# A change to a kernel

A Trainium2 kernel in raw Bass for eight cores. Each change is traced through the code before it is run; then its result is given, and at the end why.

## The inputs

From the reference program:

~~~python
D_MODEL = 2048
BATCH = 1
SEQ = 512
DEPTH = 1
D_RNN = 2048
RNN_BLOCKS = 16
RNN_BLOCK = D_RNN // RNN_BLOCKS
RNN_CONV = 4
LRU_C = 8.0
D_CONV = 2048
CONF_WIDTH = 31
MEM_LEN = 256
XA_HEADS = 4
XA_HEAD_DIM = D_MODEL // XA_HEADS
N_KEYS = 128
N_EXPERTS = N_KEYS * N_KEYS
PEER_HEADS = 8
PEER_KEY_DIM = 128
PEER_HALF = PEER_KEY_DIM // 2
PEER_TOPK = 16
PEER_HK = PEER_HEADS * PEER_TOPK
PEER_TOKEN_BLOCK = 128
DN_ALPHA = (2 * DEPTH) ** 0.25
DN_BETA = (8 * DEPTH) ** -0.25
LN_EPS = 1e-5
IN_WIDTH = 2 * D_RNN + 2 * D_CONV + 2 * D_MODEL
IN_SPLITS = (D_RNN, 2 * D_RNN, 2 * D_RNN + D_CONV, 2 * D_RNN + 2 * D_CONV, 2 * D_RNN + 2 * D_CONV + D_MODEL)
kernel_name = 'hybrid_rglru_conformer_peer_deepnorm'
~~~

The reference program's inputs, by name, type and shape, before any split over the cores:

~~~text
x: float32 [1, 512, 2048]
mem: float32 [1, 256, 2048]
w_in: float32 [1, 2048, 12288]
b_in: float32 [1, 12288]
rnn_conv_w: float32 [1, 4, 2048]
rnn_conv_b: float32 [1, 2048]
rnn_w_a: float32 [1, 16, 128, 128]
rnn_b_a: float32 [1, 2048]
rnn_w_x: float32 [1, 16, 128, 128]
rnn_b_x: float32 [1, 2048]
rnn_lambda: float32 [1, 2048]
w_rnn_out: float32 [1, 2048, 2048]
conf_dw_w: float32 [1, 31, 2048]
conf_dw_b: float32 [1, 2048]
conf_ln_g: float32 [1, 2048]
conf_ln_b: float32 [1, 2048]
w_conf_out: float32 [1, 2048, 2048]
b_conf_out: float32 [1, 2048]
w_mix_out: float32 [1, 2048, 2048]
ln1_g: float32 [1, 2048]
ln1_b: float32 [1, 2048]
xa_w_q: float32 [1, 2048, 2048]
xa_w_k: float32 [1, 2048, 2048]
xa_w_v: float32 [1, 2048, 2048]
xa_w_o: float32 [1, 2048, 2048]
ln2_g: float32 [1, 2048]
ln2_b: float32 [1, 2048]
peer_w_q: float32 [1, 2048, 1024]
peer_sub_keys: float32 [1, 2, 128, 64]
peer_u: float32 [1, 16384, 2048]
peer_v: float32 [1, 16384, 2048]
ln3_g: float32 [1, 2048]
ln3_b: float32 [1, 2048]
~~~

## The kernel

This version passes the check below. Parts that the changes do not touch are left out, as marked.

~~~python
from contextlib import ExitStack
import concourse.bass as bass
from concourse import mybir
F32 = mybir.dt.float32
F32R = mybir.dt.float32r
U32 = mybir.dt.uint32
ACT = mybir.ActivationFunctionType
ALU = mybir.AluOpType
AX_X = mybir.AxisListType.X
CORES = 8
P = 128
D = 2048
HALF = D // 2
SEQ = 512
OWN = SEQ // CORES
KC = D // P
HK = KC // 2
BANK = 512
M = 256
RNN_K, CONF_K = 4, 31
WIN = 96
HALO = WIN - OWN
HEADS, HD = 4, 512
HC = HD // P
PH, NK, TOPK, PKH = 8, 128, 16, 64
# ... lines 26 to 28 left out
GELU_C = 0.7978845608028654
GELU_A = 0.044715
COLS = {}
# ... lines 32 to 34 left out
    COLS[_name] = _n
    _n += _w
NCOLS = _n
IDENT, PAIRS, ONES, DIAG, STACK = range(5)
ROWS = ("b_cg", "b_ca", "b_grnn", "b_gconf", "b_out")
LN_ROWS = ("g1", "be1", "g2", "be2", "g3", "be3")
NLN = len(LN_ROWS)
SLOTS_ALL = 13
PARTS = PHH
QUADS = OWN // PARTS
QUAD = P // PARTS
# ... lines 46 to 53 stand in the diff
class Count:
    def __init__(self, sem, known):
        self.sem, self.known, self.values = sem, known, {}
    def mark(self, name):
        assert name not in self.values, name
        self.values[name] = len(self.values) + 1
        return 1
# ... lines 61 to 77 stand in the diff
LATER = [(n, k) for n in ("mix", "q") for k in range(KC)] + [("k", c) for c in HEAD_CHUNKS]
LATER += [(n, k) for n in ("v", "xo", "pq") for k in range(HK if n == "pq" else KC)]
def load_order():
    order = []
    for q, t in enumerate(FIRST):
        order += [("xw", q), t]
    order += [("xr", 0)]
    for c, tiles in enumerate(SLOTS):
        for i, t in enumerate(tiles):
            order.append(t)
# ... lines 88 to 90 left out
def program(nc, dram, known):
    top = ExitStack()
    counts = {}
    with top:
        def sb(name, shape, dt=F32, ctx=top):
            return ctx.enter_context(nc.sbuf_tensor(name, shape, dt))
        def sem(name):
            return top.enter_context(nc.semaphore(name))
        def count(name):
            counts[name] = Count(sem(name), known.get(name) if known else None)
            return counts[name]
        psum = top.enter_context(nc.psum_tensor("psum", [P, 8, BANK], F32))
        def pair(p):
            return psum[:, 2 * p:2 * p + 2, :].rearrange("p b n -> p (b n)")
        consts = sb("consts", [P, 5 * P])
        square = [consts[:, k * P:(k + 1) * P] for k in range(5)]
        vec = sb("vec", [P, NCOLS])
# ... lines 108 to 114 left out
        xres = sb("residual", [P, HALF])
        cwin = sb("conf_window", [P, KC * WIN])
        hown = sb("h_own", [P, HALF])
        actx = ExitStack()
        xc = sb("lru_conv", [P, SEQ], ctx=actx)
        r1 = {i: sb(f"conv{i}", [P, HALF], ctx=actx) for i in range(4)}
        xp = sb("lru_padded", [P, RNN_K - 1 + SEQ], ctx=actx)
        la, ix, av, tv, sq = (sb(f"lru_{n}", [P, SEQ], ctx=actx) for n in ("la", "ix", "a", "tanh", "root"))
        gw = sb("lru_gates", [P, 2 * GATES], ctx=actx)
        mask = sb("mask", [P, SEQ], ctx=actx)
# ... lines 125 to 160 left out
        t1, t2, gfm = tm
        sp = [cst[:, k * KC:(k + 1) * KC] for k in range(8)]
        *cst_sum, conf_mean, conf_sd = (cstat[:, k * OWN:(k + 1) * OWN] for k in range(4))
        cwq, keys = cwin[:, 0:HALF], cwin[:, HALF:HALF + 2 * NK]
        qk_tm = [t1, hown]
        cand, eq, junk = cwq, hown, [t1, t2]
# ... lines 167 to 175 stand in the diff
        def slots_of(name, k=0):
            v = vec[:, COLS[name] + k * KC:COLS[name] + (k + 1) * KC]
            return v.unsqueeze(2).to_broadcast([P, KC, OWN])
        def by_slot(v):
            return v.rearrange("p (s t) -> p s t", t=OWN)
        V, A, E, G = count("vector_done"), count("scalar_done"), count("tensor_done"), count("pool_done")
        tile_used = count("tile_used")
# ... lines 183 to 187 left out
        row_in = {n: sem(f"in_{n}") for n in ("b_cg0", "b_cg1", "b_ca0", "b_ca1") + ROWS[2:]}
# ... lines 189 to 192 left out
        before = {}
# ... lines 194 to 200 left out
        def tile(t):
            return ring[place[t]]
# ... lines 203 to 207 left out
        def load_row(eng, name, dst):
            if name[:-1] in row_names:
                src = dram["rows"][ROWS.index(name[:-1])]
                k = int(name[-1])
                for n, start, w in ((OWN, 0, BANK), (HALO, BANK, M)):
                    for b in range(P // n):
                        part = src[k * HALF + b * w:k * HALF + (b + 1) * w]
                        eng.dma_start(dst[b * n:(b + 1) * n, start:start + w], part.unsqueeze(0).to_broadcast([n, w]))\
                           .then_inc(row_in[name], 16)
                return
            src = dram["rows"][ROWS.index(name)]
            for k in range(2):
                eng.dma_start(dst[k * OWN:(k + 1) * OWN, :],
                              src[k * HALF:(k + 1) * HALF].unsqueeze(0).to_broadcast([OWN, HALF]))\
                   .then_inc(row_in[name], 16)
        with nc.Block() as block:
            @block.sync
            def _(sp):
                def load(t):
                    if t[0] == "xw":
                        sp.dma_start(x[:, t[1] * D:(t[1] + 1) * D], dram["xw"][t[1]]).then_inc(x_in[t[1]], 16)
                        return
                    if before[t] is not None:
                        sp.wait_ge(tile_used.sem, tile_used.at(before[t]))
                    n = dram[t[0]].shape[-1]
                    sp.dma_start(tile(t)[:, 0:n], dram[t[0]][t[1]]).then_inc(loaded[place[t]], 16)
                def load_gates(c):
                    i = c // GATE_PAIR
                    if i > 1:
                        sp.wait_ge(E.sem, E.at(f"gates{c - GATE_PAIR - 1}"))
                    sp.dma_start(gw[:, (i % 2) * GATES:(i % 2 + 1) * GATES], dram["gates_w"][i]).then_inc(gw_in[i % 2], 16)
                for t in order_a:
                    if t[0] == "xr" and t[1] % GATE_PAIR == 1 and t[1] > GATE_PAIR:
                        load_gates(t[1] - 1)
                    load(t)
                    if t == ("xr", 0):
                        sp.dma_start(vec[:, :], dram["vecs"]).then_inc(vec_in, 16)
                        sp.dma_start(mask[:, :], dram["mask"].to_broadcast([P, SEQ])).then_inc(mask_in, 16)
                        sp.dma_start(consts[:, :], dram["consts"]).then_inc(const_in, 16)
                        load_gates(0)
                        load_gates(GATE_PAIR)
                    if t == ("rnn", KC - 1):
                        sp.wait_ge(tile_used.sem, tile_used.at(("xr", KC - 1)))
                        sp.dma_start(mem[:, :].rearrange("p (m n) -> p m n", m=2),
                                     dram["mem"].rearrange("(m p) n -> p m n", p=P)).then_inc(mem_in, 16)
# ... lines 253 to 260 stand in the diff
                        sp.dma_start(keys, dram["keys"]).then_inc(keys_in, 16)
                sp.wait_ge(A.sem, A.at("x2_hi"))
                sp.wait_ge(V.sem, V.at("x2_lo"))
                for part, src in enumerate((x2_hi, x2_lo)):
                    for k in range(2):
                        sp.dma_start(x_rows[part * OWN:(part + 1) * OWN, k * HALF:(k + 1) * HALF].bitcast(F32),
                                     src[k * OWN:(k + 1) * OWN, :].bitcast(F32)).then_inc(rows_moved, 16)
                for b in range(2):
                    sp.wait_ge(V.sem, V.at(f"ln3_x{b}"))
                    sp.dma_start(dram["out"][:, b * BANK:(b + 1) * BANK], xres[:, b * BANK:(b + 1) * BANK])\
                      .then_inc(out_sent, 16)
                sp.wait_ge(out_sent, 32)
            @block.gpsimd
# ... lines 274 to 293 stand in the diff
                for g in range(PARTS):
                    pool.memset(wide_e[g][:, :], 0.0).then_inc(G.sem, G.mark(f"wide_e{g}"))
                    pool.memset(wide_g[g][:, :], 0.0).then_inc(G.sem, G.mark(f"wide_g{g}"))
                pool.iota(iota_u[:, :], [[1, TOPK]], base=0, channel_multiplier=0).then_inc(G.sem, G.mark("iota"))
                for g in range(2 * OWN):
                    if g < OWN and g % QUADS == 0:
                        pool.wait_ge(V.sem, V.at(f"rows{g // QUADS}"))
                    if g < SLOTS_ALL:
                        pool.wait_ge(tile_used.sem, tile_used.at(last[g]))
                    else:
                        old = g - SLOTS_ALL
                        if old < OWN:
                            pool.wait_ge(V.sem, V.at(f"dot{old}_1"))
# ... lines 307 to 313 left out
            def _(pe):
                def square_tile(p, lhs, t, first, last, w=HALF):
# ... lines 316 to 321 left out
                    ins.then_inc(tile_used.sem, tile_used.mark(t))
                def window_tile(t):
# ... lines 324 to 335 left out
                    ins.then_inc(tile_used.sem, tile_used.mark(t))
                def transposes(name, src, p, halves_of=None):
                    for j in range(HK):
                        if halves_of and j % 4 == 0:
                            pe.wait_ge(V.sem, V.at(f"{halves_of}{j // 4}"))
                        ins = pe.transpose(psum[:, 2 * p + j // 4, (j % 4) * P:(j % 4 + 1) * P],
                                           src[:, j * P:(j + 1) * P], square[IDENT])
# ... lines 343 to 354 stand in the diff
                    pe.wait_ge(gw_in[c // GATE_PAIR % 2], 16 * (c // GATE_PAIR // 2 + 1))
                    pe.wait_ge(V.sem, V.at(f"conv{c}_{RNN_K - 1}"))
                    if c:
                        pe.wait_ge(A.sem, A.at(f"thi{c - 1}"))
                    for j in range(2):
                        start = (c % (2 * GATE_PAIR)) * 2 * P + j * P
                        ins = pe.matmul(psum[:, 2 + j, :], gw[:, start:start + P], xc[:, :], start=True, stop=True)
                    ins.then_inc(E.sem, E.mark(f"gates{c}"))
                def window_transposes(k):
                    pe.wait_ge(V.sem, V.at(f"c{k}"))
                    for to, start, matrix in ((win_own["cg"], 0, IDENT), (win_halo["cg"], BANK, DIAG)):
                        for j in range(to.shape[-1] // P):
                            ins = pe.matmul(to[:, j * P:(j + 1) * P], t2[:, start + j * P:start + (j + 1) * P],
                                            square[matrix], start=True, stop=True)
                    ins.then_inc(E.sem, E.mark(f"T_c{k}"))
                def conf_stat(i):
                    pe.wait_ge(V.sem, V.at(f"conf_sum{i}"))
                    pe.matmul(psum[:, 4 + i, 0:OWN], square[ONES], cst_sum[i], start=True, stop=True)\
                      .then_inc(E.sem, E.mark(f"conf_stat{i}"))
                def lru_out(k):
                    pe.wait_ge(V.sem, V.at("gconf"))
                    pe.wait_ge(V.sem, V.at("r_first" if k < HK else f"own{k}"))
                    square_tile(3, hown[:, at(k)], ("rnn", k), k == 0, k == KC - 1)
                for q, t in enumerate(FIRST):
                    pe.wait_ge(x_in[q], 16)
# ... lines 380 to 398 stand in the diff
                        if n in ("cg0", "ca0", "ca1"):
                            window_tile(t)
                        elif n == "cg1":
                            pe.wait_ge(A.sem, A.at("cwin0_1"))
                            window_tile(t)
                        elif n == "cfo":
                            pe.wait_ge(V.sem, V.at("conf_out"))
                            square_tile(2, r1[0][:, at(k)], t, k == 0, k == KC - 1)
                        elif n == "rnn":
                            lru_out(k)
                        else:
                            if n != "gr":
# ... lines 411 to 419 stand in the diff
                transposes("merged", t1, 2)
                pe.wait_ge(A.sem, A.at("merged_fm"))
                pe.wait_ge(V.sem, V.at("merged_fm"))
                def norm_row(n, i, p):
                    pe.wait_ge(ln_in, 32)
                    row = 2 * (n - 1) + i
                    for b in range(2):
                        ins = pe.matmul(psum[:, 2 * (p + i) + b, :], row_pick[:, row * P:(row + 1) * P],
# ... lines 428 to 436 left out
                for k in range(KC):
                    square_tile(3, t2[:, at(k)], ("mix", k), k == 0, k == KC - 1)
                    if k in (5, 7, 9, 11):
                        i = (k - 5) // 2
                        if i >= 2:
                            done = V if i % 2 else A
                            pe.wait_ge(done.sem, done.at(f"mem_t{i - 2}"))
# ... lines 444 to 607 left out
                pe.wait_ge(V.sem, V.at(f"dot{OWN - 1}_1"))
# ... lines 609 to 624 left out
            def _(act):
                def window_tanh(k):
                    act.wait_ge(V.sem, V.at(f"cg{k}"))
                    act.activation(t1[:, 0:BANK + M], t1[:, 0:BANK + M], ACT.Tanh, scale=0.5)\
                       .then_inc(A.sem, A.mark(f"th_c{k}"))
                def window_in(k):
                    act.wait_ge(E.sem, E.at(f"T_c{k}"))
                    for i, (n, src, w) in enumerate(((OWN, win_own["cg"], BANK), (HALO, win_halo["cg"], M))):
                        to = HALO if n == OWN else 0
                        win = cwin[:, :].rearrange("p (b j h t) -> p b j h t", b=P // n, h=2, t=WIN)
                        act.activation(win[:, :, :, k, to:to + n],
                                       src.rearrange("p (j b t) -> p b j t", b=P // n, t=n),
                                       ACT.Copy, scale=0.5).then_inc(A.sem, A.mark(f"cwin{k}_{i}"))
                def lru_first(c):
                    act.wait_ge(V.sem, V.at(f"xp{c}"))
                    if c:
                        act.wait_ge(V.sem, V.at(f"ix{c - 1}"))
                    act.activation(xc[:, :], xp[:, 0:SEQ], ACT.Identity, scale=col("rnn_w", c),
                                   bias=col("rnn_b", c)).then_inc(A.sem, A.mark(f"conv{c}_0"))
                def lru_second(c):
                    act.wait_ge(E.sem, E.at(f"gates{c}"))
                    if c:
                        act.wait_ge(V.sem, V.at(f"own{c - 1}"))
                    act.activation(la[:, :], psum[:, 2, :], ACT.Tanh, bias=half_b[:, c:c + 1], scale=0.5)\
                       .then_inc(A.sem, A.mark(f"thr{c}"))
                    act.activation(ix[:, :], psum[:, 3, :], ACT.Tanh, bias=half_b[:, KC + c:KC + c + 1], scale=0.5)\
                       .then_inc(A.sem, A.mark(f"thi{c}"))
                    act.wait_ge(V.sem, V.at(f"la{c}"))
                    act.activation(tv[:, :], la[:, :], ACT.Tanh, scale=decay[:, c:c + 1])\
                       .then_inc(A.sem, A.mark(f"tanh{c}"))
                    act.activation(sq[:, :], la[:, :], ACT.Exp, scale=decay[:, KC + c:KC + c + 1])\
                       .then_inc(A.sem, A.mark(f"a2{c}"))
                    act.activation(av[:, :], la[:, :], ACT.Exp, scale=decay[:, c:c + 1])\
                       .then_inc(A.sem, A.mark(f"a{c}"))
                    act.wait_ge(V.sem, V.at(f"m2{c}"))
                    act.activation(sq[:, :], sq[:, :], ACT.Sqrt, scale=-1.0).then_inc(A.sem, A.mark(f"root{c}"))
                def first_bank(name, dst, p, scale=1.0):
                    act.activation(dst[:, 0:BANK], psum[:, 2 * p, :], ACT.Copy, scale=scale)\
                       .then_inc(A.sem, A.mark(name))
                act.wait_ge(V.sem, V.at("sp_abs"))
                act.activation(sp[0], sp[1], ACT.Exp, scale=-1.0).then_inc(A.sem, A.mark("sp_exp"))
                act.wait_ge(V.sem, V.at("sp_w"))
# ... lines 667 to 708 stand in the diff
                           .then_inc(A.sem, A.mark("conf_sd"))
# ... lines 710 to 716 stand in the diff
                    act.wait_ge(V.sem, V.at(f"{name}_mean"))
                    act.activation(scratch, z, ACT.Square, bias=stat[:, 2:3], accum_out=stat[:, 1:2])\
                       .then_inc(A.sem, A.mark(f"{name}_sum1"))
# ... lines 720 to 722 left out
                for i in (0, 2):
                    act.wait_ge(E.sem, E.at(f"T_mem{i}"))
                    act.activation(mem_t[:, i * 4 * M:(i + 1) * 4 * M], pair(0), ACT.Copy)\
# ... lines 726 to 728 left out
                act.wait_ge(tile_used.sem, tile_used.at(("mix", KC - 1)))
                first_bank("x1_fm", t2, 0)
                act.wait_ge(tile_used.sem, tile_used.at(("q", KC - 1)))
# ... lines 732 to 734 left out
                def keys_out(j):
                    act.wait_ge(tile_used.sem, tile_used.at(("k", HEAD_CHUNKS[j * HC + HC - 1])))
# ... lines 737 to 752 left out
                def p_mem_in(g):
                    act.wait_ge(E.sem, E.at(f"pm{g}_0"))
                    act.activation(pm_t[:, g * D:g * D + HALF], pair(1), ACT.Copy).then_inc(A.sem, A.mark(f"pm{g}_0"))
# ... lines 756 to 768 left out
                act.wait_ge(tile_used.sem, tile_used.at(("v", HK - 1)))
# ... lines 770 to 774 left out
                act.wait_ge(tile_used.sem, tile_used.at(("xo", KC - 1)))
                first_bank("x2_fm", t2, 0)
                act.activation(x2_hi[:, :], xres[:, :], ACT.Copy).then_inc(A.sem, A.mark("x2_hi"))
# ... lines 778 to 780 left out
                act.wait_ge(tile_used.sem, tile_used.at(("pq", HK - 1)))
                act.activation(t1[:, P:BANK], psum[:, 3, P:], ACT.Copy).then_inc(A.sem, A.mark("pq_tm_others"))
# ... lines 783 to 788 left out
                for i in range(PARTS):
                    act.wait_ge(V.sem, V.at(f"arg{i}"))
                    g = slice(i * QUADS, (i + 1) * QUADS)
                    act.activation(poly[:, g], poly[:, g], ACT.Tanh, scale=GELU_C).then_inc(A.sem, A.mark(f"gelu{i}"))
                act.wait_ge(A.sem, A.at("root_table2"))
                act.activation(stat[:, 7:8], eps[:, :], ACT.Sqrt).then_inc(A.sem, A.mark("root_table3"))
                norm("ln3", 2, xres[:, :], t1[:, :])
            @block.vector
            def _(dve):
                def own(ins, name):
                    ins.then_inc(V.sem, V.mark(name))
                    dve.wait_ge(V.sem, V.at(name))
                def window_gate(k):
                    for n in ("b_cg", "b_ca"):
                        dve.wait_ge(row_in[f"{n}{k}"], 16 * (P // OWN + P // HALO))
# ... lines 804 to 810 stand in the diff
                           .then_inc(V.sem, V.mark(f"{n}{k}"))
                    dve.wait_ge(V.sem, V.at(f"ca{k}"))
                    dve.wait_ge(A.sem, A.at(f"th_c{k}"))
                    dve.scalar_tensor_tensor(t2[:, 0:BANK + M], t1[:, 0:BANK + M], 1.0, t2[:, 0:BANK + M], ALU.add, ALU.mult)\
                       .then_inc(V.sem, V.mark(f"c{k}"))
                def lru_first(c):
                    dve.wait_ge(tile_used.sem, tile_used.at(("xr", c)))
                    if c:
# ... lines 819 to 825 stand in the diff
                        if k == 1:
                            dve.wait_ge(V.sem, V.at(f"xp{c}"))
                            dve.wait_ge(A.sem, A.at(f"conv{c}_0"))
                        else:
                            dve.wait_ge(V.sem, V.at(f"conv{c}_{k - 1}"))
# ... lines 831 to 860 stand in the diff
                    if c < HK:
                        dve.tensor_copy(hown[:, at(c)], la[:, SEQ - OWN:]).then_inc(V.sem, V.mark(f"own{c}"))
                    else:
                        dve.scalar_tensor_tensor(hown[:, at(c)], la[:, SEQ - OWN:], 0.5, gfm[:, at(c)], ALU.mult, ALU.mult)\
                           .then_inc(V.sem, V.mark(f"own{c}"))
                def spread_t(v):
                    return v.unsqueeze(1).to_broadcast([P, KC, OWN])
                def second_bank(name, dst, p, scale=None):
                    if scale is None:
# ... lines 870 to 888 left out
                own(dve.tensor_tensor(lw, lw, a4, ALU.add), "sp_9")
                dve.tensor_scalar(decay[:, 0:KC], lw, -4.0, None, ALU.mult).then_inc(V.sem, V.mark("decay0"))
                dve.tensor_scalar(decay[:, KC:], lw, -8.0, None, ALU.mult).then_inc(V.sem, V.mark("decay1"))
# ... lines 892 to 954 stand in the diff
                        b = by_slot(r1[0][:, :])
# ... lines 956 to 961 stand in the diff
                dve.wait_ge(tile_used.sem, tile_used.at(("cfo", KC - 1)))
                dve.wait_ge(row_in["b_out"], 32)
                own(dve.scalar_tensor_tensor(cwq, pair(2), 0.5, cwq, ALU.mult, ALU.add), "y_conf")
# ... lines 965 to 971 stand in the diff
                dve.wait_ge(V.sem, V.at("gated_conf"))
                dve.tensor_tensor(t1[:, :], t1[:, :], cwq, ALU.add).then_inc(V.sem, V.mark("merged"))
                dve.wait_ge(E.sem, E.at("T_merged"))
                second_bank("merged_fm", t2, 2, 0.5)
                def norm(name, bank, rows_at):
# ... lines 977 to 986 left out
                    for b in range(2):
                        part = slice(b * BANK, (b + 1) * BANK)
# ... lines 989 to 993 left out
                for i in (1, 3):
                    dve.wait_ge(E.sem, E.at(f"T_mem{i}"))
                    dve.tensor_copy(mem_t[:, i * 4 * M:(i + 1) * 4 * M], pair(1)).then_inc(V.sem, V.mark(f"mem_t{i}"))
                dve.wait_ge(tile_used.sem, tile_used.at(("mix", KC - 1)))
# ... lines 998 to 1002 left out
                dve.wait_ge(tile_used.sem, tile_used.at(("q", KC - 1)))
# ... lines 1004 to 1006 left out
                def keys_out(j):
                    dve.wait_ge(tile_used.sem, tile_used.at(("k", HEAD_CHUNKS[j * HC + HC - 1])))
# ... lines 1009 to 1024 left out
                def p_mem_in(g):
                    dve.wait_ge(E.sem, E.at(f"pm{g}_1"))
                    dve.tensor_copy(pm_t[:, g * D + HALF:(g + 1) * D], pair(2)).then_inc(V.sem, V.mark(f"pm{g}_1"))
# ... lines 1028 to 1071 left out
                def pick_experts(g):
                    dve.wait_ge(E.sem, E.at(f"key_scores{g}"))
                    own16, place16 = s16[g], i16u[g]
                    first, second = (own16[:, k * TOPK:(k + 1) * TOPK] for k in range(2))
# ... lines 1076 to 1109 left out
                    part = slice(g * QUADS, (g + 1) * QUADS)
# ... lines 1111 to 1123 left out
                for t in range(OWN):
# ... lines 1125 to 1140 left out
                    if t % QUADS == QUADS - 1:
# ... lines 1142 to 1152 left out
                        for k in range(PARTS):
                            start, step = i * QUADS * OWN + k, OWN + PARTS
                            part = slice(k * QUAD, (k + 1) * QUAD)
# ... lines 1156 to 1162 left out
def kernel(**inputs):
# ... lines 1164 to 1179 left out
    def by_slot(v):
        return v.reshape(-1, 2, HK, P).transpose(3, 0, 2, 1).reshape(P, -1)
    w_xr, w_gr, w_ca, w_cg, w_grnn, w_gconf = (a["w_in"][0][:, i * D:(i + 1) * D] for i in range(6))
    b_xr, b_gr, b_ca, b_cg, b_grnn, b_gconf = (a["b_in"][0][i * D:(i + 1) * D] for i in range(6))
# ... lines 1184 to 1212 left out
    for n in range(CORES):
        window = x[n * OWN:n * OWN + SEQ]
# ... lines 1215 to 1222 left out
        own = window[-OWN:].reshape(OWN, 2, HALF).transpose(1, 0, 2).reshape(P, HALF)
# ... lines 1224 to 1226 left out
    def build(known):
        nc = bacc.Bacc("TRN2", target_bir_lowering=False, num_devices=CORES)
        dram = {n: nc.dram_tensor(f"d_{n}", v.shape, F32, kind="ExternalInput").ap() for n, v in maps[0].items()}
        dram["out"] = nc.dram_tensor("out", (P, HALF), F32, kind="ExternalOutput").ap()
        return nc, program(nc, dram, known)
    _, known = build(None)
    nc, _ = build(known)
# ... lines 1234 to 1236 left out
~~~

## The check

Each version is built for the chip and then run in the instruction-level simulator with its race detector on. The run must end, and the outputs must be finite and agree with the reference within bounds. A version can fail by a data race, a semaphore race, a deadlock, NaN or inf, wrong values, a read of memory that it has not written, or a refusal by the build. The simulator fills memory that was never written with NaN and refuses most reads of bytes that still belong to an earlier tile. The race detector takes semaphore waits and drains, with what follows from them, as order. Queue order serves between TensorE's matmuls and transposes, except in the row-tile case below; on another engine it does not order a compute instruction's write after an earlier compute instruction's read, whatever the distance. It also counts as data races, when nothing orders them, two engines on one PSUM bank and 32-partition quadrant, reads included; two matmuls from different row tiles of one tiling mode into one bank and quadrant; and two Pool instructions in which different Q7 cores both read or both write the same 16 partitions, the cores being counted from each operand's start partition. A wait on an engine's compute instruction covers its earlier compute instructions. Most reads of SBUF or PSUM bytes last written under another tensor's name are refused, padding included.

## Change 1, to the kernel above

~~~diff
--- before.py
+++ after.py
@@ -46,8 +46,8 @@
 GATE_PAIR = 2
 GATES = GATE_PAIR * 2 * P
 EARLY_DOTS = 8
-POOL_TAPS = 18
-TAP_SLOTS = {7: range(0, 4), 8: range(4, 7), 9: range(7, 10), 10: range(10, CONF_K - POOL_TAPS)}
+TAPS = [(h, k) for h in range(2) for k in range(CONF_K)]
+TAP_SLOTS = dict(zip(range(3, 11), (8, 8, 6, 9, 6, 8, 8, 9)))
 def at(c):
     start = (c % HK) * P + (c // HK) * OWN
     return slice(start, start + OWN)
@@ -61,17 +61,13 @@
     def at(self, name):
         return self.known[name] if self.known else 1
 def mixer_order():
-    window = [(n, k) for n in ("cg0", "ca0", "cg1", "ca1") for k in range(HK)]
-    others = [(n, k) for n in ("gr", "grnn", "gconf", "cfo", "rnn") for k in range(KC)]
-    early, cfo = 10, others.index(("cfo", 0))
-    others = others[:cfo] + others[cfo + KC:cfo + KC + early] + others[cfo:cfo + KC] + others[cfo + KC + early:]
-    first, window = window[:4], window[4:]
-    slots = []
-    for n_window, n_other in zip([4, 4, 4] + [4] * 4 + [0] * 9, [2, 2, 3, 3, 3, 3, 3, 6, 7, 6, 5, 5, 7, 7, 7, 6]):
-        tiles = [others[:n_other], window[:n_window]]
-        slots.append(tiles[1] + tiles[0] if len(slots) == 6 else tiles[0] + tiles[1])
-        others, window = others[n_other:], window[n_window:]
-    return first, slots, others
+    names = ("cg0", "ca0"), ("cg1", "ca1"), ("gr", "grnn", "gconf", "rnn", "cfo")
+    window0, window1, squares = ([(n, k) for n in part for k in range(KC if part is names[2] else HK)] for part in names)
+    gr, grnn, gconf, rnn, cfo = (squares[i * KC:(i + 1) * KC] for i in range(5))
+    early, late = rnn[:KC - 4], rnn[KC - 4:]
+    slots = [window0[4:10], window0[10:], gr[:4] + window1[:3], window1[3:10], window1[10:] + gr[4:5], gr[5:12], gr[12:],
+             grnn[:7], grnn[7:], gconf[:HK], gconf[HK:], early[:6], early[6:11], early[11:] + cfo[:4], cfo[4:10], cfo[10:]]
+    return window0[:4], slots, late
 FIRST, SLOTS, REST = mixer_order()
 HEAD_ORDER = (0, 2, 1, 3)
 HEAD_CHUNKS = [hd * HC + k for hd in HEAD_ORDER for k in range(HC)]
@@ -167,9 +163,7 @@
         pq_fm = gfm
         win_own = {"cg": psum[:, 4, :], "ca": psum[:, 5, :]}
         win_halo = {"cg": psum[:, 1, 0:M], "ca": psum[:, 1, M:2 * M]}
-        SECOND_BANK = 9
-        def xr_bank(c):
-            return psum[:, c % 2 if c >= SECOND_BANK else 0, :]
+        xr_bank = psum[:, 0, :]
         KEY_BANKS = (0, 1, 6, 0)
         def col(name, k=0):
             return vec[:, COLS[name] + k:COLS[name] + k + 1]
@@ -253,8 +247,8 @@
                         sp.dma_start(ln_rows[:, :], dram["ln_rows"]).then_inc(ln_in, 16)
                         sp.dma_start(row_pick[:, :], dram["ln_row_pick"]).then_inc(ln_in, 16)
                     if t == ("ca0", 0):
-                        load_row(sp, "b_cg0", r1[0])
-                        load_row(sp, "b_ca0", r1[1])
+                        load_row(sp, "b_cg0", r1[2])
+                        load_row(sp, "b_ca0", r1[3])
                 for t in order_b:
                     load(t)
                     if t == ("pq", 0):
@@ -274,20 +268,6 @@
             def _(pool):
                 pool.memset(eps[:, :], EPS).then_inc(G.sem, G.mark("eps"))
                 pool.memset(xp[:, 0:RNN_K - 1], 0.0).then_inc(G.sem, G.mark("pad"))
-                pool.wait_ge(A.sem, A.at("cwin1_1"))
-                pool.wait_ge(V.sem, V.at("c1"))
-                win = cwin[:, :].rearrange("p (s t) -> p s t", t=WIN)
-                for k in range(CONF_K - POOL_TAPS, CONF_K):
-                    first = k == CONF_K - POOL_TAPS
-                    dst = r1[2] if first else r1[3]
-                    if not first:
-                        pool.wait_ge(G.sem, G.at(f"add{k - 1}"))
-                    pool.tensor_tensor(by_slot(dst[:, :]), win[:, :, k + 2:k + 2 + OWN], slots_of("conf_w", k), ALU.mult)\
-                        .then_inc(G.sem, G.mark(f"add{k}" if first else f"tap{k}"))
-                    if not first:
-                        pool.wait_ge(G.sem, G.at(f"tap{k}"))
-                        pool.tensor_tensor(r1[2][:, :], r1[2][:, :], r1[3][:, :], ALU.add)\
-                            .then_inc(G.sem, G.mark(f"add{k}"))
                 pool.wait_ge(V.sem, V.at("o_tm"))
                 pool.wait_ge(A.sem, A.at("o_tm"))
                 pool.memset(spread[:, :], 0.0).then_inc(G.sem, G.mark("spread"))
@@ -343,12 +323,10 @@
                     ins.then_inc(E.sem, E.mark(f"T_{name}"))
                 def xr(c):
                     in_ring(pe, ("xr", c))
-                    if c == SECOND_BANK:
-                        pe.wait_ge(A.sem, A.at("cwin1_1"))
-                    elif c:
-                        pe.wait_ge(V.sem, V.at(f"xp{c - 1 if c < SECOND_BANK else c - 2}"))
+                    if c:
+                        pe.wait_ge(V.sem, V.at(f"xp{c - 1}"))
                     for k in range(KC):
-                        ins = pe.matmul(xr_bank(c), tile(("xr", c))[:, k * P:(k + 1) * P], x[:, k * SEQ:(k + 1) * SEQ],
+                        ins = pe.matmul(xr_bank, tile(("xr", c))[:, k * P:(k + 1) * P], x[:, k * SEQ:(k + 1) * SEQ],
                                         start=k == 0, stop=k == KC - 1)
                     ins.then_inc(tile_used.sem, tile_used.mark(("xr", c)))
                 def lru_gates(c):
@@ -380,19 +358,20 @@
                     window_tile(t)
                 for c in range(KC):
                     xr(c)
-                    if c:
-                        lru_gates(c - 1)
-                    if c == 3:
+                    if c == 2:
                         pe.wait_ge(const_in, 16)
                         window_transposes(0)
-                    if c == 6:
+                    if c == 5:
+                        window_transposes(1)
+                    if c == 7:
                         pe.wait_ge(A.sem, A.at("gr_tm"))
                         pe.wait_ge(V.sem, V.at("gr_tm"))
                         transposes("gr", xres, 3)
-                    if c == 7:
-                        window_transposes(1)
+                    if c == 12:
+                        conf_stat(1)
                     for i, t in enumerate(SLOTS[c]):
-                        if i == len(SLOTS[c]) // 2:
+                        if i == (len(SLOTS[c]) + 1) // 2:
+                            lru_gates(c)
                             if c == 11:
                                 conf_stat(0)
                         n, k = t
@@ -411,9 +390,6 @@
                                 taken = "gr_bias" if n == "grnn" else "grnn"
                                 pe.wait_ge(V.sem, V.at(taken))
                             square_tile(3, xown(k), t, k == 0, k == KC - 1)
-                    if c == 12:
-                        conf_stat(1)
-                lru_gates(KC - 1)
                 for t in REST:
                     lru_out(t[1])
                 pe.wait_ge(V.sem, V.at("merged"))
@@ -667,42 +643,35 @@
                 act.activation(sp[3], sp[2], ACT.Ln).then_inc(A.sem, A.mark("sp_ln"))
                 act.wait_ge(vec_in, 16)
                 for c in range(KC):
-                    if c == 3:
-                        window_tanh(0)
+                    if c in (2, 5):
+                        window_tanh(c // 5)
                     if c == 7:
-                        window_tanh(1)
-                    if c == 6:
                         act.wait_ge(tile_used.sem, tile_used.at(("gr", KC - 1)))
                         first_bank("gr_tm", xres, 3)
+                    if c == 8:
+                        act.wait_ge(V.sem, V.at("gelu"))
+                        load_row(act, "b_grnn", xres)
+                    if c == 11:
+                        act.wait_ge(V.sem, V.at(f"conv_add1_{CONF_K - 1}"))
+                        load_row(act, "b_out", cwq)
+                    lru_first(c)
+                    if c in (2, 5):
+                        window_in(c // 5)
+                    if c == 2:
+                        act.wait_ge(V.sem, V.at("ca0"))
+                        load_row(act, "b_cg1", r1[2])
+                        load_row(act, "b_ca1", r1[3])
+                    if c == 7:
+                        act.wait_ge(V.sem, V.at("gr_arg"))
+                        act.activation(xres[:, :], xres[:, :], ACT.Tanh, scale=GELU_C).then_inc(A.sem, A.mark("gr_tanh"))
                     if c == 9:
                         act.wait_ge(V.sem, V.at("grnn"))
+                        load_row(act, "b_gconf", xres)
                         act.activation(t1[:, :], t1[:, :], ACT.Tanh, scale=0.5).then_inc(A.sem, A.mark("th_rnn"))
-                        load_row(act, "b_gconf", xres)
-                    if c == 12:
+                    if c == 11:
                         act.wait_ge(V.sem, V.at("gconf"))
                         act.dma_start(xres[:, :], dram["x_own"]).then_inc(res_in, 16)
                         act.activation(t2[:, :], t2[:, :], ACT.Tanh, scale=0.5).then_inc(A.sem, A.mark("th_conf"))
-                    if c == 12:
-                        act.wait_ge(V.sem, V.at("conf_center"))
-                        act.activation(r1[1][:, :], r1[0][:, :], ACT.Square).then_inc(A.sem, A.mark("conf_sq"))
-                    if c in (3, 7):
-                        window_in(c // 7)
-                    if c == 8:
-                        act.wait_ge(V.sem, V.at("gelu"))
-                        load_row(act, "b_grnn", xres)
-                    if c == 3:
-                        act.wait_ge(V.sem, V.at("c0"))
-                        load_row(act, "b_cg1", r1[0])
-                        load_row(act, "b_ca1", r1[1])
-                    if c:
-                        lru_second(c - 1)
-                    lru_first(c)
-                    if c == 10:
-                        act.wait_ge(V.sem, V.at("join"))
-                        load_row(act, "b_out", cwq)
-                    if c == 6:
-                        act.wait_ge(V.sem, V.at("gr_arg"))
-                        act.activation(xres[:, :], xres[:, :], ACT.Tanh, scale=GELU_C).then_inc(A.sem, A.mark("gr_tanh"))
                     if c == 12:
                         act.wait_ge(E.sem, E.at("conf_stat1"))
                         act.activation(conf_sd, psum[:, 5, 0:OWN], ACT.Sqrt, bias=eps[:, :])\
@@ -710,7 +679,10 @@
                         act.wait_ge(V.sem, V.at("conf_affine"))
                         act.activation(r1[1][:, :], r1[0][:, :], ACT.Tanh, scale=0.5)\
                            .then_inc(A.sem, A.mark("conf_tanh"))
-                lru_second(KC - 1)
+                    lru_second(c)
+                    if c == 11:
+                        act.wait_ge(V.sem, V.at("conf_center"))
+                        act.activation(r1[1][:, :], r1[0][:, :], ACT.Square).then_inc(A.sem, A.mark("conf_sq"))
                 act.wait_ge(E.sem, E.at("T_merged"))
                 first_bank("merged_fm", t2, 2, scale=0.5)
                 def norm(name, bank, z, scratch):
@@ -804,7 +776,7 @@
                     if k:
                         dve.wait_ge(E.sem, E.at("T_c0"))
                     dve.wait_ge(tile_used.sem, tile_used.at((f"ca{k}", HK - 1)))
-                    for n, to, row in (("cg", t1, r1[0]), ("ca", t2, r1[1])):
+                    for n, to, row in (("cg", t1, r1[2]), ("ca", t2, r1[3])):
                         dve.tensor_tensor(to[:, 0:BANK], win_own[n], row[:, 0:BANK], ALU.add)\
                            .then_inc(V.sem, V.mark(f"{n}{k}_own"))
                         dve.tensor_tensor(to[:, BANK:BANK + M], win_halo[n], row[:, BANK:BANK + M], ALU.add)\
@@ -819,7 +791,7 @@
                         dve.wait_ge(V.sem, V.at(f"conv{c - 1}_3"))
                     else:
                         dve.wait_ge(G.sem, G.at("pad"))
-                    dve.scalar_tensor_tensor(xp[:, RNN_K - 1:], xr_bank(c), col("b_xr", c), mask[:, :],
+                    dve.scalar_tensor_tensor(xp[:, RNN_K - 1:], xr_bank, col("b_xr", c), mask[:, :],
                                              ALU.add, ALU.mult).then_inc(V.sem, V.mark(f"xp{c}"))
                 def lru_conv(c):
                     for k in range(1, RNN_K):
@@ -831,30 +803,33 @@
                         dve.scalar_tensor_tensor(xc[:, :], xp[:, k:k + SEQ], col("rnn_w", k * KC + c), xc[:, :],
                                                  ALU.mult, ALU.add).then_inc(V.sem, V.mark(f"conv{c}_{k}"))
                 win = cwin[:, :].rearrange("p (s t) -> p s t", t=WIN)
-                def tap_product(k):
-                    dst = r1[0] if k == 0 else r1[1]
-                    own(dve.tensor_tensor(by_slot(dst[:, :]), win[:, :, k + 2:k + 2 + OWN], slots_of("conf_w", k), ALU.mult),
-                        f"tap{k}")
-                def tap_sum(k):
+                def by_half(v, h):
+                    return v.rearrange("p (j h t) -> p j h t", h=2, t=OWN)[:, :, h, :]
+                def weights_of(name, h, k=0):
+                    v = vec[:, COLS[name] + k * KC:COLS[name] + (k + 1) * KC]
+                    return v.rearrange("p (j h) -> p j h", h=2)[:, :, h].unsqueeze(2).to_broadcast([P, HK, OWN])
+                def tap(h, k):
                     if k == 0:
-                        own(dve.tensor_tensor(by_slot(r1[0][:, :]), by_slot(r1[0][:, :]), slots_of("conf_b"), ALU.add),
-                            "conv_add0")
-                    else:
-                        own(dve.tensor_tensor(r1[0][:, :], r1[0][:, :], r1[1][:, :], ALU.add), f"conv_add{k}")
-                def lru_second(c, tap=None):
+                        dve.wait_ge(A.sem, A.at(f"cwin{h}_1"))
+                    src = win[:, :, k + 2:k + 2 + OWN].rearrange("p (j h) t -> p j h t", h=2)[:, :, h, :]
+                    acc, product = by_half(r1[0][:, :], h), by_half((r1[1] if k else r1[0])[:, :], h)
+                    own(dve.tensor_tensor(product, src, weights_of("conf_w", h, k), ALU.mult), f"tap{h}_{k}")
+                    own(dve.tensor_tensor(acc, acc, product if k else weights_of("conf_b", h), ALU.add),
+                        f"conv_add{h}_{k}")
+                def lru_second(c, taps):
                     dve.wait_ge(A.sem, A.at(f"thr{c}"))
                     dve.scalar_tensor_tensor(la[:, :], la[:, :], 1.0, mask[:, :], ALU.add, ALU.mult)\
                        .then_inc(V.sem, V.mark(f"la{c}"))
                     dve.wait_ge(A.sem, A.at(f"thi{c}"))
                     dve.scalar_tensor_tensor(ix[:, :], ix[:, :], 1.0, xc[:, :], ALU.add, ALU.mult)\
                        .then_inc(V.sem, V.mark(f"ix{c}"))
-                    if tap is not None:
-                        tap_product(tap)
+                    for t in taps[:1]:
+                        tap(*t)
                     dve.wait_ge(A.sem, A.at(f"a2{c}"))
                     dve.scalar_tensor_tensor(sq[:, :], sq[:, :], 1.0, tv[:, :], ALU.add, ALU.mult)\
                        .then_inc(V.sem, V.mark(f"m2{c}"))
-                    if tap is not None:
-                        tap_sum(tap)
+                    for t in taps[1:]:
+                        tap(*t)
                     dve.wait_ge(A.sem, A.at(f"root{c}"))
                     own(dve.scalar_tensor_tensor(ix[:, :], ix[:, :], 0.5, sq[:, :], ALU.mult, ALU.mult), f"u{c}")
                     own(dve.tensor_tensor_scan(la[:, :], av[:, :], ix[:, :], 0.0, ALU.mult, ALU.add), f"h{c}")
@@ -892,63 +867,37 @@
                 dve.tensor_scalar(half_b[:, :], vec[:, COLS["b_a"]:COLS["b_a"] + 2 * KC], 0.5, None, ALU.mult)\
                    .then_inc(V.sem, V.mark("half_b"))
                 dve.wait_ge(mask_in, 16)
+                taps = list(TAPS)
                 for c in range(KC):
-                    if c == 3:
-                        window_gate(0)
+                    mine, taps = taps[:TAP_SLOTS.get(c, 0)], taps[TAP_SLOTS.get(c, 0):]
+                    if c in (2, 5):
+                        window_gate(c // 5)
                     if c == 7:
-                        window_gate(1)
-                    if c == 6:
                         dve.wait_ge(tile_used.sem, tile_used.at(("gr", KC - 1)))
                         second_bank("gr_tm", xres, 3)
-                    if c == 12:
-                        dve.wait_ge(tile_used.sem, tile_used.at(("gconf", KC - 1)))
-                        dve.wait_ge(row_in["b_gconf"], 32)
-                        dve.tensor_tensor(t2[:, :], pair(3), xres[:, :], ALU.add).then_inc(V.sem, V.mark("gconf"))
-                    if c == 6:
-                        dve.wait_ge(E.sem, E.at("T_gr"))
-                        own(dve.tensor_tensor(by_slot(gfm[:, :]), by_slot(pair(3)), slots_of("b_gr"), ALU.add), "gr_bias")
-                    if c == 12:
-                        dve.wait_ge(E.sem, E.at("conf_stat0"))
-                        own(dve.tensor_copy(conf_mean, psum[:, 4, 0:OWN]), "conf_mean")
-                        dve.tensor_tensor(by_slot(r1[0][:, :]), by_slot(r1[0][:, :]), spread_t(conf_mean), ALU.subtract)\
-                           .then_inc(V.sem, V.mark("conf_center"))
-                        dve.wait_ge(A.sem, A.at("conf_sq"))
-                        dve.tensor_reduce(cst_sum[1], r1[1][:, :].rearrange("p (s t) -> p t s", t=OWN), AX_X, ALU.add)\
-                           .then_inc(V.sem, V.mark("conf_sum1"))
-                    if c == 8:
-                        dve.wait_ge(A.sem, A.at("gr_tanh"))
-                        own(dve.scalar_tensor_tensor(gfm[:, :], xres[:, :], 1.0, gfm[:, :], ALU.add, ALU.mult), "gelu")
                     if c == 9:
-                        done, gelu = (v[:, :].rearrange("p (j h t) -> p j h t", h=2, t=OWN)[:, :, 0, :]
-                                      for v in (hown, gfm))
-                        dve.wait_ge(V.sem, V.at(f"own{HK - 1}"))
-                        dve.scalar_tensor_tensor(done, done, 0.5, gelu, ALU.mult, ALU.mult)\
-                           .then_inc(V.sem, V.mark("r_first"))
-                    if c == 7:
-                        dve.wait_ge(A.sem, A.at("cwin0_1"))
-                        dve.wait_ge(A.sem, A.at("cwin1_1"))
-                    if c:
-                        lru_second(c - 1, TAP_SLOTS[c][0] if c in TAP_SLOTS else None)
-                    lru_first(c)
-                    lru_conv(c)
-                    if c == 6:
-                        own(dve.tensor_tensor(xres[:, :], gfm[:, :], gfm[:, :], ALU.mult), "gr_sq")
-                        own(dve.tensor_scalar(xres[:, :], xres[:, :], GELU_A, 1.0, ALU.mult, ALU.add), "gr_poly")
-                        dve.tensor_tensor(xres[:, :], xres[:, :], gfm[:, :], ALU.mult).then_inc(V.sem, V.mark("gr_arg"))
-                    if c == 8:
                         dve.wait_ge(tile_used.sem, tile_used.at(("grnn", KC - 1)))
                         dve.wait_ge(row_in["b_grnn"], 32)
                         dve.wait_ge(E.sem, E.at("T_c1"))
                         dve.tensor_tensor(t1[:, :], pair(3), xres[:, :], ALU.add).then_inc(V.sem, V.mark("grnn"))
-                    if c in TAP_SLOTS:
-                        for k in TAP_SLOTS[c][1:]:
-                            tap_product(k)
-                            tap_sum(k)
-                    if c == 10:
-                        dve.wait_ge(G.sem, G.at(f"add{CONF_K - 1}"))
-                        own(dve.tensor_tensor(r1[0][:, :], r1[0][:, :], r1[2][:, :], ALU.add), "join")
+                    if c == 11:
+                        dve.wait_ge(tile_used.sem, tile_used.at(("gconf", KC - 1)))
+                        dve.wait_ge(row_in["b_gconf"], 32)
+                        dve.tensor_tensor(t2[:, :], pair(3), xres[:, :], ALU.add).then_inc(V.sem, V.mark("gconf"))
                         dve.tensor_reduce(cst_sum[0], r1[0][:, :].rearrange("p (s t) -> p t s", t=OWN), AX_X, ALU.add)\
                            .then_inc(V.sem, V.mark("conf_sum0"))
+                    if c == 12:
+                        dve.wait_ge(A.sem, A.at("conf_sq"))
+                        dve.tensor_reduce(cst_sum[1], r1[1][:, :].rearrange("p (s t) -> p t s", t=OWN), AX_X, ALU.add)\
+                           .then_inc(V.sem, V.mark("conf_sum1"))
+                    lru_first(c)
+                    lru_conv(c)
+                    if c == 7:
+                        dve.wait_ge(E.sem, E.at("T_gr"))
+                        own(dve.tensor_tensor(by_slot(gfm[:, :]), by_slot(pair(3)), slots_of("b_gr"), ALU.add), "gr_bias")
+                        own(dve.tensor_tensor(xres[:, :], gfm[:, :], gfm[:, :], ALU.mult), "gr_sq")
+                        own(dve.tensor_scalar(xres[:, :], xres[:, :], GELU_A, 1.0, ALU.mult, ALU.add), "gr_poly")
+                        dve.tensor_tensor(xres[:, :], xres[:, :], gfm[:, :], ALU.mult).then_inc(V.sem, V.mark("gr_arg"))
                     if c == 12:
                         dve.wait_ge(A.sem, A.at("conf_sd"))
                         own(dve.reciprocal(conf_sd, conf_sd), "conf_rstd")
@@ -956,6 +905,23 @@
                         own(dve.tensor_tensor(b, b, spread_t(conf_sd), ALU.mult), "conf_scaled")
                         own(dve.tensor_tensor(b, b, slots_of("conf_g"), ALU.mult), "conf_gain")
                         dve.tensor_tensor(b, b, slots_of("conf_be"), ALU.add).then_inc(V.sem, V.mark("conf_affine"))
+                    for t in mine[3:]:
+                        tap(*t)
+                    lru_second(c, mine[:3])
+                    if c == 7:
+                        dve.wait_ge(A.sem, A.at("gr_tanh"))
+                        own(dve.scalar_tensor_tensor(gfm[:, :], xres[:, :], 1.0, gfm[:, :], ALU.add, ALU.mult), "gelu")
+                        done, gelu = (v[:, :].rearrange("p (j h t) -> p j h t", h=2, t=OWN)[:, :, 0, :]
+                                      for v in (hown, gfm))
+                        dve.wait_ge(V.sem, V.at(f"own{HK - 1}"))
+                        dve.scalar_tensor_tensor(done, done, 0.5, gelu, ALU.mult, ALU.mult)\
+                           .then_inc(V.sem, V.mark("r_first"))
+                    if c == 11:
+                        dve.wait_ge(E.sem, E.at("conf_stat0"))
+                        own(dve.tensor_copy(conf_mean, psum[:, 4, 0:OWN]), "conf_mean")
+                        dve.tensor_tensor(by_slot(r1[0][:, :]), by_slot(r1[0][:, :]), spread_t(conf_mean), ALU.subtract)\
+                           .then_inc(V.sem, V.mark("conf_center"))
+                    if c == 12:
                         dve.wait_ge(A.sem, A.at("conf_tanh"))
                         dve.scalar_tensor_tensor(r1[0][:, :], r1[1][:, :], 1.0, r1[0][:, :], ALU.add, ALU.mult)\
                            .then_inc(V.sem, V.mark("conf_out"))
@@ -965,7 +931,6 @@
                 dve.wait_ge(A.sem, A.at("th_conf"))
                 dve.scalar_tensor_tensor(cwq, t2[:, :], 1.0, cwq, ALU.add, ALU.mult)\
                    .then_inc(V.sem, V.mark("gated_conf"))
-                lru_second(KC - 1)
                 dve.wait_ge(tile_used.sem, tile_used.at(("rnn", KC - 1)))
                 dve.wait_ge(A.sem, A.at("th_rnn"))
                 own(dve.scalar_tensor_tensor(t1[:, :], t1[:, :], 1.0, pair(3), ALU.add, ALU.mult), "gated_rnn")
~~~

### Trace

**Step 1. The hunks, in order.**
- Constants: `POOL_TAPS` is gone. `TAPS` is 62 pairs (h, k), and `TAP_SLOTS` gives counts for slots 3 to 10.
- `mixer_order`: new tile order, and REST is four rnn tiles.
- `xr_bank` becomes PSUM bank 0 only.
- sync: the rows b_cg0 and b_ca0 go to r1[2] and r1[3].
- gpsimd: the conformer taps and their `G` marks are removed.
- tensor: `xr` waits on `xp{c-1}`, `lru_gates(c)` moves into slot c, and window transposes, `gr` transposes and `conf_stat` are moved.
- scalar: `lru_second(c)` now follows `lru_first(c)`, and windows, row loads and tanhs are moved.
- vector: `window_gate` rows, a `tap(h, k)` by halves, `lru_second(c, taps)`, a rearranged main loop, and the tail `lru_second(KC - 1)` removed.

**Step 2. Tile order.** Does each tile appear once? FIRST is window0[0:4], and slots 0 and 1 take window0[4:16]. Window1 is cut 3, 7 and 6 over slots 2 to 4, and gr is cut 4, 1, 7 and 4 over slots 2, 4, 5 and 6. grnn is cut 7 and 9, gconf 8 and 8. Early rnn is 6, 5 and 1, cfo is 4, 6 and 6, and REST is rnn 12 to 15. Every family is complete and k ascends, so start and stop fall on the right tiles.

**Step 3. PSUM bank 0 and the gates.** `xr(c)` waits for `xp{c-1}`, the only reader of bank 0. Gates c write banks 2 and 3 after `thi{c-1}`. Scalar reads them after `gates{c}`. xc is rewritten by `conv{c}_0` after `ix{c-1}`, and Scalar saw `gates{c-1}` in `lru_second(c-1)`. These orders hold.

**Step 4. Windows.** Window 0: the gate at c = 2 needs (ca0, 7), which is in slot 1. PE transposes wait `c0`, Scalar copies after `T_c0`, and cg1 waits `cwin0_1`. Window 1: (ca1, 7) is in slot 4, and gate, tanh and transposes are at c = 5. Rows b_cg1 and b_ca1 overwrite r1[2] and r1[3] after `V.at("ca0")`, which covers the readers. No cycle appears.

**Step 5. gr, grnn, gconf.** At c = 7 both engines copy pair(3), PE transposes, Vector makes `gr_bias`, and grnn tiles wait on that. PE reaches gates7 at i = 4 only after grnn tiles that need `gr_bias`, which Vector issues before `lru_second(7)`. `grnn` at c = 9 needs row b_grnn, issued by Scalar at c = 8 after `gelu`. `gconf` at c = 11 needs row b_gconf, issued at c = 9. `r_first` follows gelu and waits `own7`. There is no deadlock here.

**Step 6. Gate weights.** sync loads pair i before `("xr", 2i + 1)`, and gates for even c now run before PE consumes xr(c+1). The printed condition `t[1] > GATE_PAIR` also holds for t[1] = 3 and reloads i = 1, raising `gw_in[1]` by an extra 16. That makes its later waits loose in either version. How far sync runs ahead depends on left-out lines (88 to 90, 194 to 200). This stays an open risk.

**Step 7. The removed Pool block.** The waits on `add30` and `join` go too. `eps` is read by Scalar at c = 12. Vector waits `G.at("pad")`, which covers the earlier `eps` memset, and Scalar waits `xp0`. That order survives.

**Step 8. Tap counts and shapes.** 8+8+6+9+6+8+8+9 = 62, matching `TAPS`. `(j h)` with j = 8 and h = 2 gives [P, 8, 64] for source, product and weights. Slot parity equals h in `window_in` too, so Scalar's write of window 1 at c = 5 and the h = 0 tap reads use disjoint bytes. The operands are legal for Vector.

**Step 9. The order in which taps run.** In what order does slot 3 execute them? `mine` is (0,0) to (0,7). The loop reaches `for t in mine[3:]: tap(*t)` first, and only then `lru_second(c, mine[:3])`. The sequence on Vector is therefore k = 3, 4, 5, 6, 7, then 0 inside `lru_second`, then 1 and 2. In `tap`, only k = 0 initialises: `product = by_half((r1[1] if k else r1[0]), h)` writes the accumulator itself and then adds `conf_b`. Any other k does `own(dve.tensor_tensor(acc, acc, product ...))`, which reads r1[0].

Who wrote r1[0] before tap (0,3)? In the old code the rows b_cg and b_ca went to r1[0] and r1[1]. Now sync and Scalar load them into r1[2] and r1[3], and `window_gate` reads those. The other printed writers of r1[0] are the taps and the later conf steps. So the accumulate of (0,3) reads 8 runs of 64 floats per partition that nothing has written. The buffer is the tensor `conv0`, entered fresh in actx, and no earlier printed name covers its start.

**Step 10. Is a wait missing there as well?** The `cwin0_1` wait sits under `if k == 0`, so (0,3) runs without it. Vector already waited on `thr2` in `lru_second(2)`, and Scalar issued `cwin0_1` before `thr2`. A wait on an engine's compute instruction covers its earlier compute instructions, so the cwin read is ordered. The only fault at this point is the accumulator.

**Step 11. What would follow.** Tap (0,0) then overwrites r1[0] half 0, so taps 3 to 7 are lost. Half 1 starts at list index 31. The cumulative counts 8, 16, 22, 31 put it at c = 7, where `mine` is (1,0) to (1,5) and `mine[3:]` is (1,3), (1,4), (1,5). The same unwritten read occurs on the odd half, and three taps are lost. A run that ignored the NaN would give finite wrong values, since k = 0 replaces the NaN.

**Step 12. Remaining places.** conf_sum0, conf_stat0, conf_mean, conf_center, conf_sq, conf_sum1, conf_stat1, conf_sd, conf_affine, conf_tanh and conf_out form a chain of waits. PE reaches cfo in slot 13 after `conf_out`. b_out is loaded into cwq after `conv_add1_30`, the last tap.

**Step 13. Weighing.** The certain fault is at c = 3 on Vector: the sum of tap (0,3) reads an accumulator that k = 0 has not yet written. It happens on every schedule and before any wrong output. The NaN fill makes E the near label and wrong values the later one. The gate-weight looseness is only possible. The forecast is that the run stops on the read of never-written bytes in r1[0].

Verdict before the run: it reads memory that it has not written, or goes out of bounds (chance of passing: 3 in 100).

### Result

The version failed with a data race.

~~~text
RaceCondition: Single-core race (core 0)
READ(lru_gates) without proper synchronization with prior op WRITE(lru_gates) that updates gates_in1 to 32, but this READ only waited on gates_in1 >= 16. The prior op is SDMA packets on HWDGE queue of SP (qSPDynamicHW) engines 0,1,2,3,4,5,6,7,8,9,10,11,12,13,14,15 (#44 on engine 0).
Prior Instruction I-106 :  SP DMACopy out=[dt.float32@lru_gates_set+512:[[1024, 128], [1, 512]]] in=[dt.float32@d_gates_w_set+65536:[[512, 128], [1, 512]]] queue=qSPDynamicHW mode=Copy oob_is_err=True cce_op=AluOpType.bypass single_packet=False ant_dge_precooked=True  update:S[gates_in1]+=16
Current Instruction I-1360 :  PE Matmult wait:S[scalar_done]>=12 out=[dt.float32@psum_set+1024:[[4096, 128], [1, 512]]] in=[dt.float32@lru_conv_set:[[512, 128], [1, 512]], dt.float32@lru_gates_set+512:[[1024, 128], [1, 128]]] start_tensor_calc=True stop_tensor_calc=True tile_size=(128, 128) tile_position=(0, 0) 
~~~

## Trying a fix

Step 6 saw the reload but left it open. The write is I-106: source offset 65536 is `gates_w[1]`, destination offset 512 is gate slot 1. `load_gates(GATE_PAIR)` already loaded it after ("xr", 0); at ("xr", 3), `t[1] > GATE_PAIR` loads it again and takes gates_in1 to 32. The read, I-1360, is gates 2: start (2 % 4) * 256 = 512, wait 16 * (1 // 2 + 1) = 16. Before, `lru_gates(2)` followed `xr(3)`, whose load wait came after the reload on SP's queue. The moved `lru_gates(c)` runs before it. Pair 3's wait for 32 is likewise met too early. The repair must load each pair once; a higher wait would keep a needless write. Steps 9 and 11's tap order, a separate fault, is mended too.

~~~diff
--- before.py
+++ after.py
@@ -232,5 +232,5 @@
                     sp.dma_start(gw[:, (i % 2) * GATES:(i % 2 + 1) * GATES], dram["gates_w"][i]).then_inc(gw_in[i % 2], 16)
                 for t in order_a:
-                    if t[0] == "xr" and t[1] % GATE_PAIR == 1 and t[1] > GATE_PAIR:
+                    if t[0] == "xr" and t[1] % GATE_PAIR == 1 and t[1] > GATE_PAIR + 1:
                         load_gates(t[1] - 1)
                     load(t)
@@ -906,7 +906,7 @@
                         own(dve.tensor_tensor(b, b, slots_of("conf_g"), ALU.mult), "conf_gain")
                         dve.tensor_tensor(b, b, slots_of("conf_be"), ALU.add).then_inc(V.sem, V.mark("conf_affine"))
-                    for t in mine[3:]:
+                    for t in mine[:-3]:
                         tap(*t)
-                    lru_second(c, mine[:3])
+                    lru_second(c, mine[-3:])
                     if c == 7:
                         dve.wait_ge(A.sem, A.at("gr_tanh"))
~~~

Pairs 0 and 1 load once, and pairs 2 to 7 load before xr 5 to 15, so each slot's counts of 16 to 64 match its waits. Each refill still waits for the last gates of the pair it replaces. Taps run in list order, so k = 0 initialises each half, and empty lists stay empty. The risk is the left-out load order: gates 4 now truly wait for pair 2, and another hidden fault may remain. Chance of passing: 82 in 100.

The patched version passed the check.

The patched version passes, which confirms that each gate pair loaded once closes the reported race (it was not run on a chip). The tap slicing rests on the code: no run tested it alone. Both hunks cure, and they give up only a repeated load. In the forecast "gates 4 now truly wait for pair 2" is false: the duplicate was on `gw_in[1]`, so that wait was already sound. Pair 3's wait in gates 6 changes.

## Why change 1 failed

The rule that decides comes from the check and the message: unless the write is itself ordered after the read, the read needs a wait that covers the write, on the write's own count or on something that follows it. Before the change the PE's wait for the ("xr", 3) tile, loaded later on the same queue, most likely gave that order (`in_ring` and part of the load order are in left-out lines).

For gates 2 the duplicate rewrites identical bytes. For gates 6 the wait can be met without the pair 3 load, so a chip could use old weights (not run). The Trainium skill's DMA page says that only the full count shows that data has landed.

The trace in hindsight. Step 6 held the cause and left it. It called only the "later waits loose in either version" and set the reload aside as an open risk. It never tested the first wait on the count, nor asked what `lru_gates(c)` before `xr(3)` removes. Step 3 checked the banks and xc, not `gw`. gates2 precedes `thr2`, which Vector needs before slot 3, so the race is met before the tap fault. Step 13 is therefore false in calling the gate-weight looseness only possible and in forecasting that the run stops at the tap fault.

The tap order fault of step 9 is real in the printed code, though no run reached it. The patched version removes it through `mine[:-3]` and `mine[-3:]`.

Step 12 is false in calling `conv_add1_30` the last tap. In slot 10 of the failing version, (1,30) runs in `mine[3:]`, and (1,22) to (1,24) follow. Scalar's b_out load into `cwq` can therefore overlap reads of `cwin` by (1,23) and (1,24), which is a further race (no run showed it), also cured by that slicing.

To carry over. When a consumer moves to before an instruction that used to come first, list every DMA that increments its semaphore, repeats included, and match each total against each wait value, the first one as well as the later ones.
